# A change to a kernel

A Trainium2 kernel in raw Bass. Each change is traced through the code before it is run; then its result is given, and at the end why.

## The inputs

From the reference program:

~~~python
D_MODEL = 1024
BATCH = 1
SEQ = 128
DEPTH = 2
DEC_BATCH = 1
DEC_SEQ = 512
PAST_LEN = 128
GRID_W = 64
ROPE_BASE = 10000.0
NORM_EPS = 1e-6
NEG_INF = -1e30
QBLOCK = 128
N_BRANCH = 4
BRANCH_W = 256
RET_H = 4
RET_DK = 64
RET_DV = 64
RET_CHUNK = 128
WIN_HQ = 4
WIN_HKV = 2
WIN_HD = 64
WINDOW = 128
WIN_BLOCK = 128
DIFF_H = 4
DIFF_D = 32
DIFF_DV = 2 * DIFF_D
MLA_H = 4
MLA_NOPE = 64
MLA_ROPE = 32
MLA_V = 64
MLA_QRANK = 256
MLA_KVRANK = 128
D_FF = 2816
CONV_W = 3
IN_SPLITS = (RET_H * RET_DK, RET_H * RET_DK, RET_H * RET_DV, RET_H * RET_DV, WIN_HQ * WIN_HD, WIN_HKV * WIN_HD, WIN_HKV * WIN_HD, DIFF_H * 2 * DIFF_D, DIFF_H * 2 * DIFF_D, DIFF_H * DIFF_DV, MLA_QRANK, MLA_KVRANK, MLA_ROPE)
IN_WIDTH = sum(IN_SPLITS)
kernel_name = 'hybrid_diffusion_step'
~~~

The reference program's inputs, by name, type and shape:

~~~text
x_prompt: float32 [1, 128, 1024]
x_sample: float32 [1, 512, 1024]
state_ret: float32 [1, 2, 2, 4, 64, 64]
cache_win_k: float32 [1, 2, 128, 2, 64]
cache_win_v: float32 [1, 2, 128, 2, 64]
cache_diff_k: float32 [1, 2, 128, 4, 64]
cache_diff_v: float32 [1, 2, 128, 4, 64]
cache_mla_ckv: float32 [1, 2, 128, 128]
cache_mla_krope: float32 [1, 2, 128, 32]
c: float32 [1, 1024]
c_ctx: float32 [1024]
w_mod: float32 [2, 1024, 6144]
b_mod: float32 [2, 6144]
g_mix: float32 [2, 1024]
w_in: float32 [2, 1024, 2720]
ret_decay: float32 [2, 2, 4]
win_sink: float32 [2, 4]
diff_lambda: float32 [2, 4, 32]
g_diff: float32 [2, 64]
g_mla_q: float32 [2, 256]
w_mla_uq: float32 [2, 256, 384]
g_mla_kv: float32 [2, 128]
w_mla_ukv: float32 [2, 128, 512]
w_branch: float32 [2, 4, 256, 1024]
w_gate: float32 [2, 1024, 4096]
b_gate: float32 [2, 4096]
w_out: float32 [2, 1024, 1024]
g_ffn: float32 [2, 1024]
w_up: float32 [2, 1024, 5632]
b_up: float32 [2, 5632]
w_conv: float32 [2, 3, 5632]
b_conv: float32 [2, 5632]
w_down: float32 [2, 2816, 1024]
g_final: float32 [1024]
~~~

## The kernel

This version passes the check below. Parts that the changes do not touch are left out, as marked.

~~~python
import math
from contextlib import ExitStack
import numpy as np
import concourse.bass as bass
from concourse import mybir
F32 = mybir.dt.float32
F32R = mybir.dt.float32r
ACT = mybir.ActivationFunctionType
ALU = mybir.AluOpType
AX = mybir.AxisListType
P = 128
D = 1024
KD = D // P
DEPTH = 2
CTX = 128
LAT = 512
TOK = CTX + LAT
T = TOK // P
NL = LAT // P
HALF = TOK // 2
# ... lines 21 to 26 left out
FFT = D_FF // P
BW = 256
# ... lines 29 to 31 left out
BANK = 512
# ... lines 33 to 55 left out
    at, where = 0, {}
# ... lines 57 to 112 left out
for a, (br, t, h) in enumerate(HEADS):
# ... lines 114 to 118 left out
    n, at = br - 1, 8 + 5 * (br - 1)
# ... lines 120 to 141 left out
for br in (1, 2, 3):
    FILLS += ([("gate", 16)] if br == 2 else []) + [item for step in FILL[br] for item in step]
FILL_BANK = {("gate", c): 7 for c in list(range(EARLY)) + [16]}
for br in (1, 2, 3):
# ... lines 146 to 148 left out
    return next(i for i, step in enumerate(FILL[br]) if ("gate", 16 * (br - 1) + 4 * mp + 3) in step)
ROUND_AT = {1: (8, 21)}
for br in (2, 3):
# ... lines 152 to 164 left out
def build(nc, a, outs):
# ... lines 166 to 168 left out
    with ctx:
        slab = nc.alloc_sbuf_tensor("slab", [P, (nc.sbuf_usable_end - 1344) // 4], F32)
        top = [1536]
        def at(name, shape, dtype=F32, offset=None):
            size = int(np.prod(shape[1:])) * 4
            if offset is None:
                offset = top[0]
                top[0] += (size + 31) // 32 * 32
            assert offset + size <= nc.sbuf_usable_end - 64, (name, offset + size)
            return nc.alloc_sbuf_tensor_at(name, shape, dtype, offset=offset)
# ... lines 179 to 184 left out
        ones = at("ones", [P, P])
# ... lines 186 to 192 left out
        state0 = at("state0", [P, 2, 2, 64])
# ... lines 194 to 205 left out
        st5 = at("st5", [P, 4, 20])
        stat = at("stat", [P, 7, 8])
        eps_c = at("eps_c", [P, 1])
        token = at("token", [P, 1])
        BASE = (top[0] + 31) // 32 * 32
        Z0, Z1, TMP, PR, PTR, OR, FM, OTR = (BASE + b for b in (0, 10240, 20480, 26624, 36864, 41984, 47104, 69632))
# ... lines 212 to 214 left out
        sq_q = at("sq_q", [P, T, BW], offset=FM + 15488)
        z_mq = at("z_mq", [P, T, 384], offset=Z1)
        v_mla = at("v_mla", [P, T + 1, BW], offset=Z0 + T * 160 * 4)
# ... lines 218 to 224 stand in the diff
        probs_x = at("probs_x", [P, 2, TOK], offset=FM + 15488)
        probs_t = at("probs_t", [P, 2, T, P], offset=PTR)
# ... lines 227 to 233 stand in the diff
        qdec = at("qdec", [P, 4, P], offset=FM + 12288)
        kd = at("kd", [P, 2, 8, 64], offset=FM + 14336)
        states = at("states", [P, 2, NL, 2, 64], offset=FM + 18432)
        st_dec = at("st_dec", [P, 2, 4, P], offset=PR)
        q_dec = at("q_dec", [P, 2, 4, P], offset=PR + 4096)
        state_c = at("state_c", [P, 4, 64], offset=PR + 8192)
        wq_t, wk_t = at("wq_t", [P, 2, TOK], offset=FM), at("wk_t", [P, 2, KEYS], offset=FM + 5120)
        dq_t, dk_t = at("dq_t", [P, 2, TOK], offset=FM), at("dk_t", [P, 2, KEYS], offset=FM + 5120)
        mq_t, mk_t = at("mq_t", [P, 4, TOK], offset=FM), at("mk_t", [P, 4, KEYS], offset=FM + 10240)
        cq_t, ckv_t = at("cq_t", [P, 2, TOK], offset=PR), at("ckv_t", [P, KEYS], offset=PR + 5120)
        o_t = [at("o_t0", [P, 2, TOK], offset=OTR), at("o_t1", [P, 2, TOK], offset=OR)]
# ... lines 245 to 274 left out
        ident = c("ident")
        ps = ctx.enter_context(nc.psum_tensor("ps", [P, 8 * BANK], F32))
        def state_of(r, n):
            return state0[:, r] if n == (0, NL - 1)[r] else states[:, r, n]
        def bank(b, lo=0, hi=BANK):
            return ps[:, b * BANK + lo:b * BANK + hi]
# ... lines 281 to 284 left out
        def tok2(b):
            return ps[:, b * BANK:(b + 2) * BANK].rearrange("p (a n) -> p a n", a=2)[:, :, 0:HALF]
        def two(ap):
            return ap.rearrange("p (a n) -> p a n", a=2)
        BMOD, GMIX, GFFN, BGATE, BUP, BCONV, GDIFF, WCONV = 0, 48, 56, 64, 96, 140, 184, (185, 229, 273)
        class Signal:
            def __init__(self, name, per_layer=1):
                self.sem, self.per = ctx.enter_context(nc.semaphore(name)), per_layer
# ... lines 293 to 308 left out
        z_mm, z_done = Signal("in_product", 6 * T), Signal("z_ready", 6 * T)
# ... lines 310 to 315 left out
        kdec_done, dmask_done = Signal("key_decay_ready"), Signal("decay_mask_ready")
        rt_mm, rt_done = Signal("ret_transposed", T), Signal("ret_qk_ready", T)
        kd_done, u_mm = Signal("keys_decayed", T), Signal("state_products", T)
# ... lines 319 to 327 stand in the diff
        norm_done = Signal("probs_normed", N_HEADS)
        pt_mm, pt_done = Signal("probs_transposed", N_HEADS), Signal("probs_t_ready", N_HEADS)
        pv_mm, oev_done = Signal("pv_product", N_HEADS // 2), Signal("heads_out", 3 * T)
# ... lines 331 to 343 left out
        vstep, vstart = Signal("vector_step"), Signal("vector_start")
        def counts(li):
            def now(sig, k):
                assert k > 0
                return li * sig.per + k
# ... lines 349 to 397 left out
        TAIL = 6 * BANK + 256
# ... lines 399 to 413 left out
        def unit_source(kind, i, li):
# ... lines 415 to 430 left out
            if kind == "up":
                src = a["w_up"][one].rearrange("l (k p) (s f) -> p (l k) s f", p=P, s=2)
# ... lines 433 to 462 left out
        def _(sp):
# ... lines 464 to 468 left out
            for li in range(DEPTH):
# ... lines 470 to 502 left out
                for u, (kind, i, _) in enumerate(UNITS):
                    src, k, n = unit_source(kind, i, li)
# ... lines 505 to 534 left out
        def _(pe):
            mm, tr = nc.tensor.matmul, nc.tensor.transpose
            pe.wait_ge(start_loaded.sem, 80)
            tr(bank(7, 0, 16), crow[:, :], ident[0:16, 0:16]).then_inc(cond_t.sem, 1)
# ... lines 539 to 548 left out
            for li in range(DEPTH):
# ... lines 550 to 584 left out
                def token_sums(i):
                    pe.wait_ge(ss_done[i].sem, now(ss_done[i], 1))
                    for t in range(T):
                        last = mm(bank(4, t, t + 1), ss[:, t * P:(t + 1) * P], ones[:, 0:1], start=True, stop=True)
                    last.then_inc(ss_mm.sem, 1)
                def spread_rstd(i):
                    pe.wait_ge(diag_done.sem, now(diag_done, i + 1))
# ... lines 592 to 598 stand in the diff
                        steps = [(k4, t) for k4 in range(4) for t in range(T)] if half == 0 else \
                            [(k4, t) for t in range(T) for k4 in range(4)]
                        for k4, t in steps:
                            k = 4 * half + k4
                            if g == 0 and t == 0:
                                pe.wait_ge(h_done.sem, now(h_done, k + 1))
                            b = (base + t) % 8
                            if k == 0 and g in (1, 4) and b < 2:
                                pe.wait_ge(z_done.sem, now(z_done, T * (g - 1) + b + 1))
                            if k == 0 and g == 5:
                                pe.wait_ge(z_done.sem, now(z_done, 3 * T + b + 1 if b < 5 else 4 * T + b - 4))
                            for q, (xi, wi) in enumerate(((0, 0), (0, 1), (1, 0))):
                                last = mm(bank(b, 0, n), (h_hi, h_lo)[xi][:, k, t * P:(t + 1) * P], w_hl[wi][:, k4, :],
# ... lines 612 to 624 stand in the diff
                    cols = slice(half * HALF, half * HALF + HALF)
                    for k in range(KD):
                        last = product3([bank(FILL_BANK[("gate", q)], 0, HALF)], w_hl, lambda w: w[:, k, m % 2 * P:(m % 2 + 1) * P], (h_hi[:, k, cols], h_lo[:, k, cols]),
# ... lines 628 to 641 left out
                def attention(br):
                    head0 = 4 * T * (br - 1)
                    for i in range(STEPS):
# ... lines 645 to 688 left out
                        if LAG <= i < 4 * T + LAG:
# ... lines 690 to 698 left out
                            for j in range(nb):
                                at_ = ps[:, TAIL:TAIL + P] if j == 4 else bank(pt_bank(br, a_), j * P, j * P + P)
# ... lines 701 to 719 left out
                pe.wait_ge(z_done.sem, now(z_done, T + 3))
                fill(("gate", 0))
                for t in range(T):
                    pe.wait_ge(z_done.sem, now(z_done, t + 1))
                    if t >= 2:
                        pe.wait_ge(rt_done.sem, now(rt_done, t - 1))
                    else:
                        pe.wait_ge(z_done.sem, now(z_done, t + 3))
                    for j in range(4):
                        last = tr(bank(2 + t % 2, j * P, j * P + P), z[0][:, t, j * P:(j + 1) * P], ident)
                    last.then_inc(rt_mm.sem, 1)
                fill(("gate", 1))
# ... lines 732 to 737 stand in the diff
                            last = mm(ps[p0:p0 + 64, (4 + t // 2) * BANK + c0:(4 + t // 2) * BANK + c0 + 64], kd[:, t % 2, 4 * r + h, :],
                                      z[1][:, t, 64 * h:64 * h + 64], start=True, stop=True)
                    last.then_inc(u_mm.sem, 1)
                fill(("gate", 2))
                for i in range(T + 1):
                    if i < T:
# ... lines 744 to 747 left out
                        for odd in range(2):
                            for j in range(2):
                                last = mm(bank(2 * (t % 2) + odd, j * P, j * P + P), rqk[64 * odd:64 * odd + 64, 2 + j, t * P:(t + 1) * P],
# ... lines 751 to 784 stand in the diff
                            src = z[0][:, t, 256:384] if t < T else cache[:, 0:128]
                        else:
                            src = z[0][:, t, r * P:(r + 1) * P]
                        last = tr(bank(b, t * P, t * P + P), src, ident)
# ... lines 789 to 794 stand in the diff
                pe.wait_ge(oev_done.sem, now(oev_done, T))
                pe.wait_ge(b_read.sem, now(b_read, 16))
                pe.wait_ge(mod_done.sem, now(mod_done, 13))
                in_product(4)
                in_product(5)
                pe.wait_ge(rope_done.sem, now(rope_done, 2))
                pe.wait_ge(z_done.sem, now(z_done, 5 * T + 4))
                for r in range(4):
# ... lines 803 to 806 left out
                    for t in range(T + (r >= 2)):
                        src = z[0][:, t, r * P:(r + 1) * P] if t < T else cache[:, 256 + (r - 2) * P:256 + (r - 1) * P]
# ... lines 809 to 811 left out
                pe.wait_ge(z_done.sem, now(z_done, 6 * T))
# ... lines 813 to 840 left out
                for c2 in range(2):
                    b = slot()
                    for q in range(2):
                        for odd in range(2):
                            rows_ = slice(64 * odd, 64 * odd + 64)
# ... lines 846 to 995 left out
        def _(sc):
            act_ = nc.scalar.activation
            sc.wait_ge(cond_raw.sem, 1)
            act_(stat[:, 0:2, :].rearrange("p a b -> p (a b)"), cond[:], ACT.Sigmoid).then_inc(cond_sig.sem, 1)
            for k in range(KD):
                sc.wait_ge(xin_t.sem, k + 1)
                act_(x[:, k, :], bank(2 * (k % 3), 0, TOK), ACT.Copy).then_inc(xin_done.sem, 1)
            for li in range(DEPTH):
# ... lines 1004 to 1006 left out
                def round_unit():
# ... lines 1008 to 1015 left out
                    act_(w_hi[s % WS][:, 0:n], raw[u % RAW][:, 0:n], ACT.Copy).then_inc(hi_done.sem, 1)
# ... lines 1017 to 1029 left out
                def take_row(i):
# ... lines 1031 to 1033 left out
                    act_(mod_row[:, i % 2, :], ps[:, mod_col(i):mod_col(i) + 256], ACT.Copy).then_inc(row_done.sem, 1)
                def norm(i):
                    sc.wait_ge(ss_mm.sem, now(ss_mm, i + 1))
                    act_(st5[:, 0, 0:T], bank(4, 0, T), ACT.Sqrt, bias=eps_c[:], scale=1.0 / D).then_inc(rms_done.sem, 1)
# ... lines 1038 to 1045 left out
                    for k in range(KD):
                        sc.wait_ge(t1_done.sem, now(t1_done, 8 * i + k + 1))
                        if k >= 2:
                            sc.wait_ge(h_done.sem, now(h_done, 8 * i + k - 1))
                        for w, (c0, c1) in enumerate(((0, CTX), (CTX, TOK))):
                            ins = act_(hf[:, k % 2, c0:c1], t1[:, k % 2, c0:c1], ACT.Identity, bias=mod[:, 24 * i + k, w:w + 1],
                                       scale=scl[:, i, k, w:w + 1])
# ... lines 1053 to 1070 stand in the diff
                    if br == 2:
                        act_(o_sq[:, :, t * P:(t + 1) * P], src, ACT.Square)
                    act_(o_t[br % 2][:, :, t * P:(t + 1) * P], src, ACT.Copy).then_inc(oev_done.sem, 1)
                def load_branch(n):
# ... lines 1075 to 1085 left out
                def attention(br):
                    head0 = 4 * T * (br - 1)
                    for i in range(STEPS):
                        if i >= LAG + 4 and (i - LAG) % 4 == 0:
                            take_heads(br, (i - LAG) // 4 - 1)
                        if i < 4 * T:
# ... lines 1092 to 1094 left out
                            for m2 in range(2 if br == 2 else 1):
# ... lines 1096 to 1099 left out
                                bias = stat[:, 1, m % 8:m % 8 + 1]
                                if br == 1:
                                    act_(stat[:, 3, m % 8:m % 8 + 1], sink[:, h:h + 1], ACT.Exp, bias=bias)
                                act_(prob(m)[:, 0:nk], bank(score_bank(m), 0, nk), ACT.Exp, bias=bias, scale=SCALES[br],
                                     accum_out=stat[:, 2, m % 8:m % 8 + 1]).then_inc(exp_done.sem, 1)
                        if LAG <= i < 4 * T + LAG:
                            a_ = head0 + i - LAG
                            nk = P * len(key_blocks(br, HEADS[a_][1]))
                            sc.wait_ge(pt_mm.sem, now(pt_mm, a_ + 1))
                            if a_ >= 4:
# ... lines 1110 to 1115 stand in the diff
                            if nk > BANK:
                                ins = act_(turned(a_)[:, 4, :], ps[:, TAIL:TAIL + P], ACT.Copy)
                            ins.then_inc(pt_done.sem, 1)
# ... lines 1119 to 1145 left out
                act_(cdec[:], lgam[:, 8:12], ACT.Exp, scale=float(P)).then_inc(tab_exp.sem, 1)
# ... lines 1147 to 1151 left out
                for t in range(T):
                    sc.wait_ge(rt_mm.sem, now(rt_mm, t + 1))
                    act_(rqk[:, :, t * P:(t + 1) * P], bank(2 + t % 2).rearrange("p (j n) -> p j n", j=4), ACT.Copy)\
                        .then_inc(rt_done.sem, 1)
                take_gate(1)
                sc.wait_ge(st_out.sem, now(st_out, 1))
                for r in range(2):
# ... lines 1159 to 1188 stand in the diff
                        for half_ in range(2):
                            for g in range(2):
                                ins = act_(wk_t[64 * half_:64 * half_ + 64, g, :], ps[64 * g:64 * g + 64, 2 * BANK:2 * BANK + KEYS], ACT.Copy)
                        ins.then_inc(qk_done.sem, 1)
                    else:
                        act_(wq_t[:, r, :], bank((4, 0)[r], 0, TOK), ACT.Copy).then_inc(qk_done.sem, 1)
# ... lines 1195 to 1201 left out
                sc.wait_ge(z_done.sem, now(z_done, 4 * T))
# ... lines 1203 to 1206 left out
                sc.wait_ge(z_done.sem, now(z_done, 5 * T))
                store(o_diff_v[0, one].rearrange("l p h d -> p (l h d)"), z[1][:, 0, 0:256])
                act_(sq_q[:], z[1][:, :, 256:512], ACT.Square).then_inc(prep_act.sem, 1)
                round_unit()
                sc.wait_ge(prep_in.sem, now(prep_in, 1))
                act_(st5[:, 1, 0:T], st5[:, 0, 0:T], ACT.Sqrt, bias=eps_c[:], scale=1.0 / BW).then_inc(prep_act.sem, 1)
                take_z(5)
                sc.wait_ge(z_done.sem, now(z_done, 6 * T))
                act_(sq_kv[:], z5[:, :, 0:128], ACT.Square).then_inc(prep_act.sem, 1)
                sc.wait_ge(prep_in.sem, now(prep_in, 2))
                act_(st5[:, 1, T:2 * T], st5[:, 0, T:2 * T], ACT.Sqrt, bias=eps_c[:], scale=1.0 / P).then_inc(prep_act.sem, 1)
                for r in range(4):
# ... lines 1219 to 1221 left out
                    if r >= 2:
                        act_(dk_t[:, r - 2, :], bank((2, 4)[r - 2], 0, KEYS), ACT.Copy).then_inc(qk_done.sem, 1)
                    else:
                        act_(dq_t[:, r, :], bank((4, 0)[r], 0, TOK), ACT.Copy).then_inc(qk_done.sem, 1)
# ... lines 1226 to 1232 left out
                def take(dst, rows_, n, src=None):
# ... lines 1234 to 1236 left out
                    act_(dst, ps[0:rows_, b * BANK:b * BANK + n] if src is None else src(b), ACT.Copy).then_inc(mla_done.sem, 1)
# ... lines 1238 to 1285 left out
                for kind, j in MLP:
                    if kind == "up":
# ... lines 1288 to 1291 left out
                        for part in range(2):
                            bias = vcol[:, BUP + FFT * part + j:BUP + FFT * part + j + 1]
# ... lines 1294 to 1316 left out
        def _(ve):
            V = nc.vector
            tt, ts, stt = V.tensor_tensor, V.tensor_scalar, V.scalar_tensor_tensor
# ... lines 1320 to 1341 left out
            for li in range(DEPTH):
# ... lines 1343 to 1348 left out
                def scale(i):
# ... lines 1350 to 1384 left out
                def take_branch(q):
# ... lines 1386 to 1391 left out
                    else:
# ... lines 1393 to 1397 left out
                        tt(to, to, part, ALU.add).then_inc(acc_sum.sem, 1)
                def attention(br):
                    head0 = 4 * T * (br - 1)
                    def softmax_bias(a_, m2):
# ... lines 1402 to 1414 left out
                        V.tensor_reduce(stat[:, 0, col], bank(b, 0, nk), AX.X, ALU.max).then_inc(vstep.sem, 1)
                        ve.wait_ge(vstep.sem, step())
                        if br == 1:
                            ts(stat[:, 0, col], stat[:, 0, col], SCALES[br], sink[:, h:h + 1], ALU.mult, ALU.max).then_inc(vstep.sem, 1)
                            ve.wait_ge(vstep.sem, step())
                            ts(stat[:, 1, col], stat[:, 0, col], -1.0, None, ALU.mult).then_inc(bias_done.sem, 1)
                        else:
                            ts(stat[:, 1, col], stat[:, 0, col], -SCALES[br], None, ALU.mult).then_inc(bias_done.sem, 1)
                    def probs_normed(a_):
# ... lines 1424 to 1429 left out
                        if br == 1:
                            tt(stat[:, 5, c0:c0 + 1], den, stat[:, 3, c0:c0 + 1], ALU.add).then_inc(vstep.sem, 1)
                            ve.wait_ge(vstep.sem, step())
                            den = stat[:, 5, c0:c0 + 1]
                        V.reciprocal(rec, den).then_inc(vstep.sem, 1)
                        ve.wait_ge(vstep.sem, step())
                        p = prob(m)[:, 0:nk]
                        if br == 2:
                            p2 = prob(m + 1)[:, 0:nk]
                            ts(p2, p2, stat[:, 4, c0 + 1:c0 + 2], lam[:], ALU.mult, ALU.mult).then_inc(vstep.sem, 1)
                            ve.wait_ge(vstep.sem, step())
                            stt(p, p, stat[:, 4, c0:c0 + 1], p2, ALU.mult, ALU.add).then_inc(norm_done.sem, 1)
                        else:
                            ts(p, p, rec, None, ALU.mult).then_inc(norm_done.sem, 1)
                    for i in range(STEPS):
                        if br > 1 and 1 <= i <= 4 * T:
                            probs_normed(head0 + i - 1)
                        if i < 4 * T:
                            for m2 in range(2 if br == 2 else 1):
                                softmax_bias(head0 + i, m2)
                        if br == 1 and 1 <= i <= 4 * T:
                            probs_normed(head0 + i - 1)
                        for kind, q in filling(br, i):
                            if kind == "branch":
# ... lines 1454 to 1461 stand in the diff
                ts(vcol[:, BGATE:BGATE + 32], vcol[:, BGATE:BGATE + 32], 0.5, None, ALU.mult).then_inc(vstep.sem, 1)
                ve.wait_ge(vstep.sem, step())
                ve.wait_ge(small.sem, now(small, 16 * N_SMALL))
                for odd in range(2):
                    half_ = slice(64 * odd, 64 * odd + 64)
                    V.tensor_copy(decay[half_, 8:12], decay[half_, 0:8].rearrange("p (c e) -> p e c", e=2)[:, odd]).then_inc(vstep.sem, 1)
# ... lines 1468 to 1470 left out
                tt(dprod[:], dl[:, :, 0, :], dl[:, :, 1, :], ALU.mult).then_inc(vstep.sem, 1)
                ve.wait_ge(vstep.sem, step())
                V.tensor_reduce(dsum[:, 0:2], dprod[:], AX.X, ALU.add).then_inc(tab_arg.sem, 1)
# ... lines 1474 to 1481 left out
                ts(s2, zc, 2.0, None, ALU.add).then_inc(vstep.sem, 1)
                ve.wait_ge(vstep.sem, step())
                V.reciprocal(q_, s2).then_inc(vstep.sem, 1)
                ve.wait_ge(vstep.sem, step())
                tt(s_, zc, q_, ALU.mult).then_inc(vstep.sem, 1)
                ve.wait_ge(vstep.sem, step())
                tt(s2, s_, s_, ALU.mult).then_inc(vstep.sem, 1)
                ve.wait_ge(vstep.sem, step())
                ts(q_, s2, 1.0 / 19, None, ALU.mult).then_inc(vstep.sem, 1)
                ve.wait_ge(vstep.sem, step())
                for n in (17, 15, 13, 11, 9, 7, 5, 3):
                    stt(q_, q_, 1.0 / n, s2, ALU.add, ALU.mult).then_inc(vstep.sem, 1)
                    ve.wait_ge(vstep.sem, step())
                stt(q_, q_, 1.0, s_, ALU.add, ALU.mult).then_inc(vstep.sem, 1)
                ve.wait_ge(vstep.sem, step())
                ts(s_, decay[:], 0.0, None, ALU.min).then_inc(vstep.sem, 1)
                ve.wait_ge(vstep.sem, step())
                stt(lgam[:], q_, -2.0, s_, ALU.mult, ALU.add).then_inc(tab_arg.sem, 1)
                stt(lam[:], dsum[:, 2:3], -1.0, dsum[:, 3:4], ALU.mult, ALU.add).then_inc(vstep.sem, 1)
                ve.wait_ge(vstep.sem, step())
                tt(lam[:], lam[:], lam_init[:], ALU.subtract).then_inc(vstep.sem, 1)
                ve.wait_ge(vstep.sem, step())
                ts(one_minus[:], lam_init[:], -1.0, 1.0, ALU.mult, ALU.add).then_inc(vstep.sem, 1)
                ve.wait_ge(vstep.sem, step())
                ts(vcol[:, GDIFF:GDIFF + 1], vcol[:, GDIFF:GDIFF + 1], one_minus[:], None, ALU.mult).then_inc(vstep.sem, 1)
# ... lines 1507 to 1509 left out
                stt(decay_f[:], decay_f[:], K8, c("upf").unsqueeze(1).to_broadcast([P, 4, P]), ALU.mult, ALU.mult)
                stt(decay_b[:], decay_b[:], K8, c("upb").unsqueeze(1).to_broadcast([P, 4, P]), ALU.mult, ALU.mult).then_inc(vstep.sem, 1)
                ve.wait_ge(vstep.sem, step())
                tt(dmask[:], decay_f[:], decay_b[:], ALU.add).then_inc(vstep.sem, 1)
# ... lines 1514 to 1526 stand in the diff
                for r in range(2):
                    for n in (range(1, NL) if r == 0 else range(NL - 2, -1, -1)):
                        before, t = (n - 1, n) if r == 0 else (n + 1, n + 2)
                        for j in range(2):
                            ins = stt(states[:, r, n, j, :], state_of(r, before)[:, j, :], cdec[:, 2 * r + j:2 * r + j + 1],
                                      u_at(t, r)[:, j, :], ALU.mult, ALU.add)
                        if r == 1 and n == 0:
                            ins.then_inc(s_done.sem, 1)
# ... lines 1535 to 1537 left out
                for t in range(T):
                    ve.wait_ge(rs_mm.sem, now(rs_mm, t + 1))
                    if t >= 2:
                        ve.wait_ge(ro_mm.sem, now(ro_mm, t - 1))
                    src = ps[:, 2 * (t % 2) * BANK:(2 * (t % 2) + 2) * BANK].rearrange("p (e n) -> p e n", e=2)[:, :, 0:256]
                    tt(st_dec[:, t % 2].rearrange("p (e j) n -> p e (j n)", e=2), src, dmask[:].rearrange("p (e j) n -> p e (j n)", e=2), ALU.mult)\
                        .then_inc(rst_done.sem, 1)
# ... lines 1545 to 1568 stand in the diff
                attention(1)
                rope(z[0][:, 1:T, :].rearrange("p t (n c) -> p t n c", c=32), 16, 8, c("c8"), c("s8"),
                     rope_tmp[2][:].rearrange("p t (n c) -> p t n c", c=32),
                     lambda t: ve.wait_ge(z_done.sem, now(z_done, 3 * T + t + 1))).then_inc(rope_done.sem, 1)
                ve.wait_ge(prep_act.sem, now(prep_act, 1))
                V.tensor_reduce(st5[:, 0, 0:T], sq_q[:], AX.X, ALU.add).then_inc(prep_in.sem, 1)
                ve.wait_ge(prep_act.sem, now(prep_act, 2))
                V.reciprocal(st5[:, 0, 0:T], st5[:, 1, 0:T]).then_inc(vstep.sem, 1)
                ve.wait_ge(vstep.sem, step())
                zq, zk = z[1][:, :, 256:512], z5[:, :, 0:128]
                tt(zq, zq, st5[:, 0, 0:T].unsqueeze(2).to_broadcast([P, T, BW]), ALU.mult).then_inc(vstep.sem, 1)
# ... lines 1580 to 1582 left out
                V.tensor_reduce(st5[:, 0, T:2 * T], sq_kv[:], AX.X, ALU.add).then_inc(prep_in.sem, 1)
                ve.wait_ge(z_done.sem, now(z_done, 6 * T))
                rope(z5[:, 1:T, 128:160].unsqueeze(2), 1, 8, c("c8"), c("s8"), rope_tmp[4][:], lambda t: None)
                ve.wait_ge(prep_act.sem, now(prep_act, 4))
                V.reciprocal(st5[:, 0, T:2 * T], st5[:, 1, T:2 * T]).then_inc(vstep.sem, 1)
                ve.wait_ge(vstep.sem, step())
                tt(zk, zk, st5[:, 0, T:2 * T].unsqueeze(2).to_broadcast([P, T, P]), ALU.mult).then_inc(vstep.sem, 1)
                ve.wait_ge(vstep.sem, step())
                tt(zk, zk, g_mkv[:].unsqueeze(1).to_broadcast([P, T, P]), ALU.mult).then_inc(prep_done.sem, 1)
                attention(2)
                for c2 in range(2):
                    ve.wait_ge(mla_done.sem, now(mla_done, 4 + c2 + 1))
                    V.reciprocal(o_rms[:, c2, :], o_rms[:, c2, :]).then_inc(vstep.sem, 1)
                    ve.wait_ge(vstep.sem, step())
                    stt(o_t[0][:, c2, :], o_t[0][:, c2, :], vcol[:, GDIFF:GDIFF + 1], o_rms[:, c2, :], ALU.mult, ALU.mult).then_inc(diff_o.sem, 1)
# ... lines 1598 to 1604 left out
                for m in range(KD):
                    ve.wait_ge(gate_sig.sem, now(gate_sig, m + 1))
                    ve.wait_ge(br_mm.sem, now(br_mm, m + 1))
                    stt(two(gprod[:]), two(sig[:, m % 2, :]), 1.0, tok2(4 * (m % 2) + 2), ALU.add, ALU.mult).then_inc(gate_read.sem, 1)
                    ve.wait_ge(gate_read.sem, now(gate_read, m + 1))
                    tt(acc[:, m, :], acc[:, m, :], gprod[:], ALU.add).then_inc(mix_acc.sem, 1)
                    ve.wait_ge(mix_h.sem, now(mix_h, m + 1))
                    stt(mix_lo[:, m, :], acc[:, m, :], 0.5, mix_hi[:, m, :].bitcast(F32), ALU.mult, ALU.subtract).then_inc(mix_done.sem, 1)
                ve.wait_ge(x_loaded.sem, now(x_loaded, 16 * KD))
                def add_square(m):
                    tt((sq if m else ss)[:], x[:, m, :], x[:, m, :], ALU.mult).then_inc(vstep.sem, 1)
# ... lines 1616 to 1706 left out
~~~

## The check

Each version is built for the chip and then run in the instruction-level simulator with its race detector on. The run must end, and the outputs must be finite and agree with the reference within bounds. A version can fail by a data race, a semaphore race, a deadlock, NaN or inf, wrong values, a read of memory that it has not written, or a refusal by the build. The simulator fills memory that was never written with NaN and refuses most reads of bytes that still belong to an earlier tile.

## Change 1, to the kernel above

~~~diff
--- before.py
+++ after.py
@@ -218,7 +218,6 @@
         rope_tmp = {1: at("rope1", [P, NL, 384], offset=TMP), 2: at("rope2", [P, NL, 512], offset=PR),
                     3: at("rope3", [P, NL, 4, 32], offset=TMP), 4: at("rope4", [P, NL, 1, 32], offset=FM + 20608)}
         dprod = at("dprod", [P, 2, 32], offset=TMP + 4096)
-        post = at("post", [P, T, BW], offset=TMP)
         decay_f = at("decay_f", [P, 4, P], offset=TMP)
         decay_b = at("decay_b", [P, 4, P], offset=TMP + 2048)
         probs = at("probs", [P, 4, TOK], offset=PR)
@@ -227,7 +226,8 @@
         probs_u = {br: at(f"probs_u{br}", [P, 2, T, P], offset=o) for br, o in ((1, FM + 11264), (2, Z0), (3, Z1))}
         o_sq = at("o_sq", [P, 2, TOK], offset=Z0 + 5120)
         o_rms = at("o_rms", [P, 2, TOK], offset=PTR)
-        o_tm = at("o_tm", [P, T, BW], offset=OR)
+        ret_sq = at("ret_sq", [P, 2, TOK], offset=OR)
+        ret_g = at("ret_g", [P, 2, TOK], offset=PTR)
         sq_kv = at("sq_kv", [P, T, P], offset=PTR)
         rqk = at("rqk", [P, 4, TOK], offset=FM)
         dmask = at("dmask", [P, 4, P], offset=FM + 10240)
@@ -319,9 +319,10 @@
         st_out, s_done = Signal("context_state"), Signal("states_ready")
         rs_mm, rst_done = Signal("ret_scores", T), Signal("ret_decayed", 2 * T)
         ro_mm, ro_done = Signal("ret_out_product", T), Signal("ret_out_ready", T)
-        post_in, post_act = Signal("post_for_scalar", 2), Signal("post_by_scalar", 3)
-        ret_o, diff_o = Signal("ret_normed"), Signal("diff_normed", 2)
-        ot_mm, ot_done = Signal("o_transposed", 2), Signal("o_t_ready", 2)
+        vc_done = Signal("values_centred", T + 1)
+        rg_mm, rg_act, rg_done = Signal("ret_gate_turned", T), Signal("ret_gate_tanh", T), Signal("ret_gate_ready", T)
+        rv_mm, rv_act = Signal("ret_square_sums", 2), Signal("ret_rms", 2)
+        ret_o, diff_o = Signal("ret_normed", 2), Signal("diff_normed", 2)
         rope_done = Signal("roped", 3)
         qk_mm, qk_done = Signal("qk_transposed", 7), Signal("qk_ready", 7)
         s_mm, bias_done, exp_done = Signal("scores", N_MAPS), Signal("softmax_bias", N_MAPS), Signal("exponents", N_MAPS)
@@ -592,7 +593,7 @@
                     for t in range(T):
                         last = mm(bank(6, t * P, t * P + P), ones[:], diag[:, t, :], start=True, stop=True)
                     last.then_inc(bc_mm.sem, 1)
-                def in_product(g):
+                def in_product(g, between=None):
                     n, base = G_COLS[g][1], Z_BASE[g]
                     for half in range(2):
                         w_hl = split_unit("in", (g, half))
@@ -612,13 +613,22 @@
                                           start=k == 0 and q == 0, stop=k == KD - 1 and q == 2)
                             if k == KD - 1:
                                 last.then_inc(z_mm.sem, 1)
+                                if between and t == 0:
+                                    between(1)
                         if half == 0:
                             last.then_inc(half_mm.sem, 1)
-                def o_transposes():
-                    for c2 in range(2):
-                        for t in range(T):
-                            last = tr(bank(2 * c2, t * P, t * P + P), o_tm[:, t, c2 * P:(c2 + 1) * P], ident)
-                        last.then_inc(ot_mm.sem, 1)
+                            if between:
+                                between(0)
+                def square_sums(c2):
+                    pe.wait_ge(ro_done.sem, now(ro_done, T))
+                    if c2:
+                        pe.wait_ge(rv_act.sem, now(rv_act, c2))
+                    for q in range(2):
+                        for odd in range(2):
+                            rows_ = slice(64 * odd, 64 * odd + 64)
+                            last = mm(ps[rows_, (5 + q) * BANK:(5 + q) * BANK + HALF], ones[rows_, 0:64], ret_sq[rows_, c2, q * HALF:(q + 1) * HALF],
+                                      start=True, stop=True)
+                    last.then_inc(rv_mm.sem, 1)
                 def gate_chunk(q):
                     n, m, half = chunk_at(q)
                     w_hl = split_unit("gate", (n, m // 2))
@@ -732,6 +742,8 @@
                 for t in range(T):
                     pe.wait_ge(kd_done.sem, now(kd_done, t + 1))
                     pe.wait_ge(z_done.sem, now(z_done, T + t + 1))
+                    if t:
+                        pe.wait_ge(vc_done.sem, now(vc_done, 1 + t))
                     for r in range(2):
                         for h in range(4):
                             p0, c0 = 64 * (h % 2), 256 * (t % 2) + 128 * r + 64 * (h // 2)
@@ -751,34 +763,40 @@
                                           rqk[64 * odd:64 * odd + 64, j, t * P:(t + 1) * P], start=True, stop=True)
                         last.then_inc(rs_mm.sem, 1)
                     if i < T:
+                        if i:
+                            pe.wait_ge(rg_done.sem, now(rg_done, i))
+                        else:
+                            pe.wait_ge(s_done.sem, now(s_done, 1))
+                        for j in range(2):
+                            last = tr(bank(6, j * P, j * P + P), z[1][:, i, 256 + j * P:256 + (j + 1) * P], ident)
+                        last.then_inc(rg_mm.sem, 1)
                         fill(("gate", 3 + i))
                     if i:
                         t = i - 1
                         pe.wait_ge(rst_done.sem, now(rst_done, 2 * t + 2))
                         pe.wait_ge(s_done.sem, now(s_done, 1))
-                        if t:
-                            pe.wait_ge(ro_done.sem, now(ro_done, t))
-                        b = 4
-                        for odd in range(2):
-                            for j in range(2):
+                        pe.wait_ge(vc_done.sem, now(vc_done, T + 1))
+                        if t >= 2:
+                            pe.wait_ge(ro_done.sem, now(ro_done, t - 1))
+                        at_ = lambda j, odd: ps[64 * odd:64 * odd + 64, (4 + t % 2) * BANK + j * P:(4 + t % 2) * BANK + (j + 1) * P]
+                        for j in range(2):
+                            for odd in range(2):
                                 h = 2 * j + odd
-                                out = bank(b + odd, 64 * j, 64 * j + 64)
-                                last = mm(out, st_dec[:, t % 2, 2 * odd + j, :], z[1][:, t, 64 * h:64 * h + 64], start=True, stop=t == 0)
-                                for r in range(2 if t else 0):
-                                    s_at = state_of(r, t - 1)
-                                    last = mm(out, q_dec[64 * odd:64 * odd + 64, t % 2, 2 * r + j, :], s_at[64 * odd:64 * odd + 64, j, :],
+                                last = mm(at_(j, odd), z[1][:, t, 64 * h:64 * h + 64], st_dec[:, t % 2, 2 * odd + j, :], start=True, stop=t == 0)
+                            for r in range(2 if t else 0):
+                                for odd in range(2):
+                                    half_ = slice(64 * odd, 64 * odd + 64)
+                                    last = mm(at_(j, odd), state_of(r, t - 1)[half_, j, :], q_dec[half_, t % 2, 2 * r + j, :],
                                               start=False, stop=r == 1)
                         last.then_inc(ro_mm.sem, 1)
                 pe.wait_ge(ro_done.sem, now(ro_done, T))
-                in_product(2)
+                in_product(2, square_sums)
                 fill(("gate", 8))
                 pe.wait_ge(z_done.sem, now(z_done, 3 * T))
-                pe.wait_ge(ret_o.sem, now(ret_o, 1))
-                o_transposes()
                 pe.wait_ge(rope_done.sem, now(rope_done, 1))
                 for r in range(3):
-                    if r:
-                        pe.wait_ge(ot_done.sem, now(ot_done, r))
+                    if r == 0:
+                        pe.wait_ge(rv_act.sem, now(rv_act, 2))
                     b = (4, 0, 2)[r]
                     for t in range(T + (r == 2)):
                         if r == 2:
@@ -789,6 +807,7 @@
                     last.then_inc(qk_mm.sem, 1)
                 fill(("gate", 9))
                 pe.wait_ge(qk_done.sem, now(qk_done, 3))
+                pe.wait_ge(ret_o.sem, now(ret_o, 2))
                 attention(1)
                 pe.wait_ge(pt_done.sem, now(pt_done, 4 * T))
                 in_product(3)
@@ -1053,18 +1072,20 @@
                         ins.then_inc(hf_done.sem, 1)
                         sc.wait_ge(hf_done.sem, now(hf_done, 8 * i + k + 1))
                         act_(h_hi[:, k, :], hf[:, k % 2, :], ACT.Copy).then_inc(hh_done.sem, 1)
-                def take_z(g):
+                def take_z(g, tiles=range(T)):
                     n, b0 = G_COLS[g][1], Z_BASE[g]
-                    for t in range(T):
+                    for t in tiles:
                         sc.wait_ge(z_mm.sem, now(z_mm, T * g + t + 1))
                         dst = z5[:, t, :] if g == 5 else z[{1: 1, 4: 1}.get(g, 0)][:, t, :]
                         act_(dst, bank((b0 + t) % 8, 0, n), ACT.Copy).then_inc(z_done.sem, 1)
                 def store(dst, src):
                     sc.dma_start(dst, src).then_inc(cache_out.sem, 16)
-                def take_o():
-                    for c2 in range(2):
-                        sc.wait_ge(ot_mm.sem, now(ot_mm, c2 + 1))
-                        act_(o_t[0][:, c2, :], bank(2 * c2, 0, TOK), ACT.Copy).then_inc(ot_done.sem, 1)
+                def take_ret_gate(t):
+                    sc.wait_ge(rg_mm.sem, now(rg_mm, t + 1))
+                    act_(ret_g[:, :, t * P:(t + 1) * P], bank(6, 0, BW).rearrange("p (k n) -> p k n", k=2), ACT.Tanh, scale=0.5).then_inc(rg_act.sem, 1)
+                def ret_root(c2):
+                    sc.wait_ge(rv_mm.sem, now(rv_mm, c2 + 1))
+                    act_(two(ret_sq[:, c2, :]), tok2(5), ACT.Sqrt, bias=eps_c[:], scale=1.0 / 64).then_inc(rv_act.sem, 1)
                 def take_heads(br, t):
                     sc.wait_ge(pv_mm.sem, now(pv_mm, 2 * (T * (br - 1) + t + 1)))
                     src = bank(6, 0, BW).rearrange("p (k n) -> p k n", k=2)
@@ -1110,6 +1131,8 @@
                                 sc.wait_ge(pv_mm.sem, now(pv_mm, a_ // 2 - 1))
                             if br == 2 and a_ == head0 + 2:
                                 sc.wait_ge(cache_out.sem, now(cache_out, 16 * 10))
+                            if br == 1 and a_ == head0:
+                                sc.wait_ge(ret_o.sem, now(ret_o, 2))
                             if br == 3 and a_ == head0:
                                 sc.wait_ge(diff_o.sem, now(diff_o, 2))
                             ins = act_(turned(a_).rearrange("p b q -> p (b q)")[:, 0:min(nk, BANK)], bank(pt_bank(br, a_), 0, min(nk, BANK)), ACT.Copy)
@@ -1159,30 +1182,29 @@
                     for j in range(2):
                         store(o_state[0, one, r, 2 * j:2 * j + 2].rearrange("l e d v -> (l e d) v"), state_c[:, 2 * r + j, :])
                 take_gate(2)
+                take_ret_gate(0)
                 take_gate(3)
                 round_unit()
                 for t in range(T):
-                    if t + 4 < 8:
+                    if t + 1 < T:
+                        take_ret_gate(t + 1)
                         take_gate(t + 4)
                     sc.wait_ge(ro_mm.sem, now(ro_mm, t + 1))
-                    b = 4
-                    src = ps[:, b * BANK:(b + 2) * BANK].rearrange("p (e n) -> p e n", e=2)[:, :, 0:128].rearrange("p e (j d) -> p e j d", j=2)
-                    act_(o_tm[:, t, :].rearrange("p (j e d) -> p e j d", j=2, e=2), src, ACT.Copy).then_inc(ro_done.sem, 1)
+                    src = bank(4 + t % 2, 0, BW).rearrange("p (k n) -> p k n", k=2)
+                    act_(ret_sq[:, :, t * P:(t + 1) * P], src, ACT.Square)
+                    act_(o_t[0][:, :, t * P:(t + 1) * P], src, ACT.Copy).then_inc(ro_done.sem, 1)
                     if t == 3:
                         round_unit()
-                sc.wait_ge(post_in.sem, now(post_in, 1))
-                act_(o_tm[:], post[:], ACT.Square).then_inc(post_act.sem, 1)
-                sc.wait_ge(post_in.sem, now(post_in, 2))
-                act_(st5[:, 3, :], st5[:, 2, :], ACT.Sqrt, bias=eps_c[:], scale=1.0 / 64).then_inc(post_act.sem, 1)
-                act_(o_tm[:], z[1][:, :, 256:512], ACT.Sigmoid).then_inc(post_act.sem, 1)
+                ret_root(0)
                 round_unit()
-                take_z(2)
+                take_z(2, range(1))
+                ret_root(1)
+                take_z(2, range(1, T))
                 round_unit()
                 sc.wait_ge(z_done.sem, now(z_done, 3 * T))
                 store(o_win_k[0, one].rearrange("l p h d -> p (l h d)"), z[0][:, 0, 256:384])
                 store(o_win_v[0, one].rearrange("l p h d -> p (l h d)"), z[0][:, 0, 384:512])
                 take_gate(8)
-                take_o()
                 for r in range(3):
                     sc.wait_ge(qk_mm.sem, now(qk_mm, r + 1))
                     if r == 2:
@@ -1454,8 +1476,6 @@
                                 take_branch(q)
                             if kind == "mod_row":
                                 take_mod(q)
-                heads = lambda ap: ap.rearrange("p t (h d) -> p (t h) d", h=4)
-                wide20 = lambda ap: ap.unsqueeze(2).to_broadcast([P, 20, 64])
                 ve.wait_ge(vec_t.sem, now(vec_t, 1))
                 V.tensor_copy(vcol[:], bank(0, 0, 317)).then_inc(vec_done.sem, 1)
                 ve.wait_ge(vec_done.sem, now(vec_done, 1))
@@ -1514,13 +1534,30 @@
                 ve.wait_ge(vstep.sem, step())
                 ts(kdec[:], kdec[:], K8, None, ALU.mult).then_inc(vstep.sem, 1)
                 ve.wait_ge(vstep.sem, step())
-                for t in range(T):
+                def centre(ap, n):
+                    V.tensor_reduce(st5[:, 0, 0:n], ap, AX.X, ALU.add).then_inc(vstep.sem, 1)
+                    ve.wait_ge(vstep.sem, step())
+                    ts(st5[:, 1, 0:n], st5[:, 0, 0:n], 1.0 / 64, None, ALU.mult).then_inc(vstep.sem, 1)
+                    ve.wait_ge(vstep.sem, step())
+                    tt(ap, ap, st5[:, 1, 0:n].unsqueeze(2).to_broadcast([P, n, 64]), ALU.subtract).then_inc(vc_done.sem, 1)
+                def centre_values(t):
+                    ve.wait_ge(z_done.sem, now(z_done, T + t + 1))
+                    centre(z[1][:, t, 0:256].rearrange("p (h d) -> p h d", h=4), 4)
+                def keys_decayed(t):
                     ve.wait_ge(z_done.sem, now(z_done, t + 1))
                     if t >= 2:
                         ve.wait_ge(u_mm.sem, now(u_mm, t - 1))
                     tt(kd[:, t % 2].rearrange("p (r h) d -> p r h d", r=2),
                        z[0][:, t, 256:512].rearrange("p (h d) -> p h d", h=4).unsqueeze(1).to_broadcast([P, 2, 4, 64]),
                        kdec[:].unsqueeze(3).to_broadcast([P, 2, 4, 64]), ALU.mult).then_inc(kd_done.sem, 1)
+                keys_decayed(0)
+                keys_decayed(1)
+                centre(state0[:].rearrange("p r j d -> p (r j) d"), 4)
+                for t in range(1, T):
+                    centre_values(t)
+                for t in range(2, T):
+                    keys_decayed(t)
+                centre_values(0)
                 u_at = lambda t, r: bank(4 + t // 2, 256 * (t % 2) + 128 * r, 256 * (t % 2) + 128 * r + 128).rearrange("p (j d) -> p j d", j=2)
                 ve.wait_ge(u_mm.sem, now(u_mm, T))
                 V.tensor_copy(state_c[:].rearrange("p c d -> p (c d)"), bank(4, 0, 256)).then_inc(st_out.sem, 1)
@@ -1545,24 +1582,16 @@
                     ve.wait_ge(rt_done.sem, now(rt_done, t + 1))
                     tt(q_dec[:, t % 2].rearrange("p (r j) n -> p r j n", r=2), rqk[:, 0:2, t * P:(t + 1) * P].unsqueeze(1).to_broadcast([P, 2, 2, P]),
                        qdec[:].rearrange("p (r j) n -> p r j n", r=2), ALU.mult).then_inc(rst_done.sem, 1)
-                ve.wait_ge(ro_done.sem, now(ro_done, T))
-                V.tensor_reduce(st5[:, 0, :], heads(o_tm[:]), AX.X, ALU.add).then_inc(vstep.sem, 1)
-                ve.wait_ge(vstep.sem, step())
-                ts(st5[:, 1, :], st5[:, 0, :], 1.0 / 64, None, ALU.mult).then_inc(vstep.sem, 1)
-                ve.wait_ge(vstep.sem, step())
-                tt(heads(post[:]), heads(o_tm[:]), wide20(st5[:, 1, :]), ALU.subtract).then_inc(post_in.sem, 1)
-                ve.wait_ge(post_act.sem, now(post_act, 1))
-                V.tensor_reduce(st5[:, 2, :], heads(o_tm[:]), AX.X, ALU.add).then_inc(post_in.sem, 1)
-                ve.wait_ge(post_act.sem, now(post_act, 2))
-                V.reciprocal(st5[:, 0, :], st5[:, 3, :]).then_inc(vstep.sem, 1)
-                ve.wait_ge(vstep.sem, step())
-                tt(heads(post[:]), heads(post[:]), wide20(st5[:, 0, :]), ALU.mult).then_inc(vstep.sem, 1)
-                ve.wait_ge(vstep.sem, step())
-                tt(post[:], post[:], z[1][:, :, 256:512], ALU.mult).then_inc(vstep.sem, 1)
-                ve.wait_ge(vstep.sem, step())
-                ve.wait_ge(post_act.sem, now(post_act, 3))
-                tt(o_tm[:], post[:], o_tm[:], ALU.mult).then_inc(ret_o.sem, 1)
-                ve.wait_ge(ret_o.sem, now(ret_o, 1))
+                    ve.wait_ge(rg_act.sem, now(rg_act, t + 1))
+                    stt(ret_g[:, :, t * P:(t + 1) * P], ret_g[:, :, t * P:(t + 1) * P], 1.0, bank(6, 0, BW).rearrange("p (k n) -> p k n", k=2),
+                        ALU.add, ALU.mult).then_inc(rg_done.sem, 1)
+                for c2 in range(2):
+                    ve.wait_ge(rv_act.sem, now(rv_act, c2 + 1))
+                    V.reciprocal(ret_sq[:, c2, :], ret_sq[:, c2, :]).then_inc(vstep.sem, 1)
+                    ve.wait_ge(vstep.sem, step())
+                    tt(ret_g[:, c2, :], ret_g[:, c2, :], ret_sq[:, c2, :], ALU.mult).then_inc(vstep.sem, 1)
+                    ve.wait_ge(vstep.sem, step())
+                    stt(o_t[0][:, c2, :], o_t[0][:, c2, :], 0.5, ret_g[:, c2, :], ALU.mult, ALU.mult).then_inc(ret_o.sem, 1)
                 rope(z[0][:, 1:T, 0:384].rearrange("p t (n c) -> p t n c", c=64), 6, 16, c("c16"), c("s16"),
                      rope_tmp[1][:].rearrange("p t (n c) -> p t n c", c=64),
                      lambda t: ve.wait_ge(z_done.sem, now(z_done, 2 * T + t + 1))).then_inc(rope_done.sem, 1)
~~~

### Trace

1. Hunks in order.
 - `post` and `o_tm` go. `ret_sq` (at OR) and `ret_g` (at PTR) arrive, 5120 B each.
 - Signals: `post_*` and `ot_*` go. `vc_done` (6), `rg_mm/rg_act/rg_done` (5) and `rv_mm/rv_act` (2) arrive, and `ret_o` goes from 1 to 2.
 - `in_product` gains `between`. `o_transposes` becomes `square_sums`, writing banks 5 and 6.
 - The state product waits for `vc_done`. Gate transposes go to bank 6. The retention output is built transposed in bank 4 or 5.
 - PE drops its `ret_o` wait before the qk transposes, gains `rv_act` 2 there, and waits for `ret_o` 2 before `attention(1)`.
 - Scalar: `take_z` takes tiles; `take_ret_gate` and `ret_root` are new; a `ret_o` wait precedes the first probs copy.
 - Vector: centring of values and of `state0`; the gate product per t; a shorter normalisation.

2. Space. PTR to OR is 41984-36864 = 5120 B, and OR to FM is 47104-41984 = 5120 B. `[P, 2, TOK]` in F32 is 2*640*4 = 5120 B. Both fit exactly, and nothing grows.

3. Centring: does PE's first state product read half-centred values? At t=0 PE needs only `kd_done` 1 and reads raw `z[1][:, 0]`. Vector rewrites that tile in `centre_values(0)`, after `keys_decayed(2)` has waited for `u_mm` 1, so the write follows the read. For t=1..4, PE waits for `vc_done` 2..5. The increments are `state0` 1, tiles 1..4 giving 2..5, and tile 0 giving 6. The output product waits for `T + 1` = 6. The counts match.

4. Does using raw u for t=0 give wrong values? `u_at` is read for r=0 at t=1..3 and for r=1 at t=4,3,2. `u_at(0)` reaches only `state_c`, the stored state, which should be uncentred. Subtracting the mean over d from values and initial states centres the linear output, so the mean subtraction of the normalisation is preserved.

5. Can the kd ring lock? `keys_decayed(0)` and `(1)` run, then tiles 1..4 need z_done up to 10, which scalar posts from in_product(1) without needing `kd`. `keys_decayed(2)` needs `u_mm` 1, which PE gives without `vc_done`. It advances. In `centre`, the reduce and the `ts` are each followed by a wait before their result is read, so the same-engine read-after-write hazard that the Trainium skill's VectorE page describes is covered.

6. Output product. `at_(j, odd)` writes 64 partitions by 128 columns. Stationary `z[1]` is 128x64 and moving `st_dec` is 128x128, so the shapes agree. State terms use K=64 on `half_` for both operands. For j=0, odd 0 and odd 1 start in different quadrants; their groups close at r=1 before j=1 starts. By the Trainium skill's PSUM page `first_mm` clears a bank by quadrant, so no open sum is lost. At t=0, `stop` is true at once. At t=2, `ro_done` 1 frees bank 4; at t=4, `ro_done` 3 frees it again.

7. Gate transposes in bank 6. At i=0, `s_done` 1 follows every vector read of u, including tile 4 in bank 6. At i=1, PE waits for `rg_done` 1, and at i=4 for `rg_done` 4. Scalar reads after `rg_mm`, vector after `rg_act`. Scalar takes ret gate 0, gate 3, then ret gates 1..4 paired with gates 4..7; PE's order is the same: transpose i, then gate 3+i. Vector posts `rg_done` t+1 before it needs `rs_mm` t+2. At t=2 it needs `ro_mm` 1, which PE posts at i=1. No cycle appears.

8. The last gate tile. At i=4, PE writes tile 4 into bank 6 and increments `rg_mm` to 5. Scalar's Tanh raises `rg_act` to 5. Vector then runs `stt(ret_g..., bank(6, 0, BW)...)` and raises `rg_done` to 5. Who waits for 5? The only wait is `pe.wait_ge(rg_done.sem, now(rg_done, i))` under `if i < T`, with i at most 4. The fifth count has no consumer.

9. What next writes bank 6? `square_sums(0)`: for q=1 the output is at `(5 + q) * BANK` = bank 6, columns 0..319, on partitions 0-63 and 64-127. That covers the 0..255 columns vector reads. Its one wait is `ro_done` 5; for c2=0 the `rv_act` wait is skipped.

10. Does `ro_done` 5 imply vector's last read through another path? At t=4, PE needs `rst_done` 2*4+2 = 10. That is posted by the `q_dec` multiply, which vector issues before the `rg_act` wait and the gate `stt`. Scalar's fifth Square and Copy wait only for `ro_mm` 5. Scalar's `take_ret_gate(4)` comes before vector's read, not after. So `ro_done` 5 can be reached with the `stt` pending.

11. Could the weights of `in_product(2)` supply the order? `split_unit` is partly unseen. Scalar rounds the high half; the printed vector code between tile 4's `stt` and the `rv_act` wait rounds nothing and signals nothing but `rg_done`. Vector then stops on `rv_act` 1, which itself needs `rv_mm` 1 from this very matmul. So no vector instruction after the `stt` can complete before `square_sums(0)`. The remaining path would be an engine left out of view that waits for `rg_done`; the printed lines give none. Half 0's matmuls give time, not an order.

12. Consequence: a TensorE write and a VectorE read of the same bytes of bank 6, unordered. The PSUM page calls two engines in one bank and quadrant a collision that hardware does not arbitrate.

13. The rest. `square_sums(1)` waits for `rv_act` 1, so banks 5 and 6 have been read. It runs after t=0 of half 1, and scalar's `take_z(2, range(1))` before `ret_root(1)` matches. Transposes into bank 4 spill into 5 and wait for `rv_act` 2. Bank 5's earlier reader, tile 3, is closed by `ro_done` 5.

14. Buffers after normalisation. `ret_g` is last read before `ret_o` 2; the first copy into `probs_t` waits for that. `ret_sq` shares OR with `o_t[1]`, which `take_heads(1, 0)` writes later on the same queue. `o_t[0]` is read by vector after `rv_act`, which follows its copies. The 0.5 factor pairs with `1 + tanh(z/2)`, which makes the sigmoid.

15. Forecast: arithmetic, counts and progress hold. The one open place is bank 6: `rg_done` 5 is never awaited before `square_sums(0)` writes there. A detector that follows semaphores should report a data race.

Verdict before the run: it fails with a data race (chance of passing: 22 in 100).

### Result

The version failed with a data race.

~~~text
PsumBankConflict: PSUM bank conflict (core 0): PE WRITE(ps) and the earlier DVE READ(ps) both use PSUM bank 6, partitions 0-31, and nothing orders them: the earlier instruction is DVE instruction #131 and engine PE is only synchronized with DVE instructions through #130.
Prior Instruction I-20614 : DVE TensorScalarPtr wait:S[ret_gate_tanh]>=5 out=[dt.float32@ret_g_106_set+512:[[1280, 128], [640, 2], [1, 128]]] in=[dt.float32@ret_g_106_set+512:[[1280, 128], [640, 2], [1, 128]], 1, dt.float32@ps_set+3072:[[4096, 128], [1, 256]]] op0=AluOpType.add reverse0=False op1=AluOpType.mult reverse1=False apply_transpose=False is_tensor_scalar_addr=False is_scalar_tensor_tensor=True is_tensor_tensor_scan=False negate_second_output=False  update:S[ret_gate_ready]++1
Current Instruction I-2181 :  PE Matmult out=[dt.float32@ps_set+3072:[[4096, 64], [1, 320]]] in=[dt.float32@ret_sq_105_set+320:[[1280, 64], [1, 320]], dt.float32@ones_60_set:[[128, 64], [1, 64]]] start_tensor_calc=True stop_tensor_calc=True tile_size=(64, 64) tile_position=(0, 0) 
~~~

## Trying a fix

Steps 8 to 11 found this fault: DVE instruction #131 is tile 4's gate `stt`, which raises S[ret_gate_ready] to 5; PE knows only #130, and its Matmult at ps_set+3072 is `square_sums(0)` with `q` = 1 in bank 6. PE must await `rg_done` T before that write.

~~~diff
--- before.py
+++ after.py
@@ -622,4 +622,5 @@
                 def square_sums(c2):
                     pe.wait_ge(ro_done.sem, now(ro_done, T))
+                    pe.wait_ge(rg_done.sem, now(rg_done, T))
                     if c2:
                         pe.wait_ge(rv_act.sem, now(rv_act, c2))
~~~

The new wait orders the last vector read of bank 6 before `square_sums(0)`. The fifth `rg_done` needs `rg_act` 5 and vector's earlier work, all posted without a square sum, so no cycle appears; the count is T per layer. Through `rv_act` it also orders tile 4's write of `ret_g` before its next vector read. Bank 5 is already closed by `ro_done`. The remaining risk is a second fault, such as reuse of OR or PTR across layers in lines left out. Chance of passing: 84 in 100.

The patched version passed the check.

The pass confirms that awaiting `rg_done` T closes the bank 6 race without a deadlock; the patched version was not run on a chip. The patch cures the fault. It adds a little more order than needed: the bank 5 matmuls at q=0 now also wait for the bank 6 read and give up that overlap, and for c2=1 the wait is redundant. The printed lines show no other place to mend.

## Why change 1 failed

The deciding rule is the message's, and the Trainium skill's PSUM page agrees: a TensorE write and a VectorE access to one bank and quadrant at once raise `PSUM_COLLISION`, and colliding reads mostly return wrong data. A run on a chip could therefore go wrong. Before the change the gate product read only SBUF, so it shared no PSUM bank with a PE write.

The trace in hindsight. The forecast before the run was right, and by the real cause. Steps 8 to 10 decided it, and they hold.

Step 3 is false in "PE needs only `kd_done` 1": the code also waits for `z_done` T + 1 = 6 there. Its conclusion stands.

Step 11 rested partly on the left-out body of `split_unit`; the message settles that no path through it orders the pair. The pass of the patched version settles, for the simulator, the doubts on centring, progress and buffer reuse.

To carry over. When a PSUM bank cycles through a loop whose wait on its reader covers only the earlier trips, find the next writer of that bank after the loop and check that its waits, directly or through other engines, put it after the last trip's reader. A wait on a parallel chain that does not include that reader gives no such order.
